# A change to a kernel

A Trainium2 kernel in raw Bass. Each change is traced through the code before it is run; then its result is given, and at the end why.

## The inputs

From the reference program:

~~~python
D_MODEL = 2048
BATCH = 1
SEQ = 256
DEPTH = 1
MIX_WIDTH = D_MODEL
ATT_WIDTH = MIX_WIDTH // 2
HGRN_WIDTH = MIX_WIDTH - ATT_WIDTH
HEAD_DIM = 128
N_ATT_HEADS = ATT_WIDTH // HEAD_DIM
N_KV_GROUPS = 2
HEADS_PER_GROUP = N_ATT_HEADS // N_KV_GROUPS
KV_WIDTH = N_KV_GROUPS * HEAD_DIM
CMP_BLOCK = 32
CMP_STRIDE = 16
SEL_BLOCK = 64
N_SEL = 16
WINDOW = 512
Q_BLOCK = 64
FORCE_BONUS = 1.0e4
ROPE_THETA = 10000.0
HGRN_HEAD_DIM = 128
N_HGRN_HEADS = HGRN_WIDTH // HGRN_HEAD_DIM
HGRN_CHUNK = 64
N_EXPERT_GROUPS = 4
EXPERTS_PER_GROUP = 8
N_EXPERTS = N_EXPERT_GROUPS * EXPERTS_PER_GROUP
EXPERT_TOP_K = 2
D_EXPERT = 512
IN_COLS = ATT_WIDTH + 6 * KV_WIDTH + 3 * N_ATT_HEADS + 4 * HGRN_WIDTH
EPS = 1e-6
kernel_name = 'hybrid_nsa_hgrn2_hmoe_block'
_drawn_inputs = setup_inputs
def setup_inputs(seed: int = 0) -> dict:
    key = jax.random.key(seed)
    ks = jax.random.split(key, 32)
    f32 = jnp.float32
    def nrm(k, shape, scale):
        return jax.random.normal(k, shape, f32) * scale
    L, D = DEPTH, D_MODEL
    offset = jax.random.randint(ks[2], (BATCH, 1), 0, 1024, dtype=jnp.int32)
    return {
        'x': nrm(ks[0], (BATCH, SEQ, D), 1.0),
        'c': nrm(ks[1], (BATCH, D), 1.0),
        'positions': offset + jnp.arange(SEQ, dtype=jnp.int32)[None, :],
        'w_ada': nrm(ks[3], (L, D, 6 * D), 0.5 * D ** -0.5),
        'b_ada': nrm(ks[4], (L, 6 * D), 0.02),
        'g_pre_mix': 1.0 + nrm(ks[5], (L, D), 0.05),
        'g_post_mix': 1.0 + nrm(ks[6], (L, D), 0.05),
        'g_pre_ffn': 1.0 + nrm(ks[7], (L, D), 0.05),
        'g_post_ffn': 1.0 + nrm(ks[8], (L, D), 0.05),
        'w_in': nrm(ks[9], (L, D, IN_COLS), D ** -0.5),
        'w_out': nrm(ks[10], (L, MIX_WIDTH, D), MIX_WIDTH ** -0.5),
        'cmp_pe_k': nrm(ks[11], (L, CMP_BLOCK, HEAD_DIM), 0.02),
        'cmp_w1_k': nrm(ks[12], (L, CMP_BLOCK * HEAD_DIM, HEAD_DIM), (CMP_BLOCK * HEAD_DIM) ** -0.5),
        'cmp_w2_k': nrm(ks[13], (L, HEAD_DIM, HEAD_DIM), HEAD_DIM ** -0.5),
        'cmp_pe_v': nrm(ks[14], (L, CMP_BLOCK, HEAD_DIM), 0.02),
        'cmp_w1_v': nrm(ks[15], (L, CMP_BLOCK * HEAD_DIM, HEAD_DIM), (CMP_BLOCK * HEAD_DIM) ** -0.5),
        'cmp_w2_v': nrm(ks[16], (L, HEAD_DIM, HEAD_DIM), HEAD_DIM ** -0.5),
        'hgrn_lb_logits': nrm(ks[17], (L + 1, HGRN_WIDTH), 0.5),
        'hgrn_g_norm': 1.0 + nrm(ks[18], (L, HGRN_WIDTH), 0.05),
        'w_group': nrm(ks[19], (L, D, N_EXPERT_GROUPS), D ** -0.5),
        'b_group': nrm(ks[20], (L, N_EXPERT_GROUPS), 0.01),
        'w_router': nrm(ks[21], (L, D, N_EXPERTS), D ** -0.5),
        'b_router': nrm(ks[22], (L, N_EXPERTS), 0.01),
        'w_gate': nrm(ks[23], (L, N_EXPERT_GROUPS, EXPERTS_PER_GROUP, D, D_EXPERT), D ** -0.5),
        'w_up': nrm(ks[24], (L, N_EXPERT_GROUPS, EXPERTS_PER_GROUP, D, D_EXPERT), D ** -0.5),
        'w_down': nrm(ks[25], (L, N_EXPERT_GROUPS, EXPERTS_PER_GROUP, D_EXPERT, D), D_EXPERT ** -0.5),
    }
def setup_inputs(seed=0):
    import zlib
    import numpy as np
    out = dict(_drawn_inputs(seed))
    spreads = {}
    factors = {'g_post_ffn': 3.885,
     'cmp_pe_k': 64.0,
     'cmp_pe_v': 8.0,
     'b_group': 3.158,
     'b_router': 6.414}
    for name, (base, spread) in spreads.items():
        noise = np.random.default_rng([zlib.crc32(name.encode()), seed]).standard_normal(out[name].shape)
        drawn = base * np.exp(spread * noise) if base else spread * noise
        out[name] = jnp.asarray(drawn.astype(out[name].dtype))
    for name, factor in factors.items():
        out[name] = (out[name] * factor).astype(out[name].dtype)
    return out
~~~

## The kernel

This version passes the check below. Parts that the changes do not touch are left out, as marked.

~~~python
from contextlib import ExitStack
import numpy as np
import concourse.bass as bass
from concourse import mybir
ALU = mybir.AluOpType
ACT = mybir.ActivationFunctionType
AX = mybir.AxisListType.X
F32 = mybir.dt.float32
I32 = mybir.dt.int32
U32 = mybir.dt.uint32
P = 128
D = 2048
S = 256
TT = S // P
KT = D // P
# ... lines 16 to 19 left out
KVG = 2
BLK = 512
NC_CMP = 15
CMP_LEN, CMP_STRIDE = 32, 16
# ... lines 24 to 28 left out
SCALE = float(HD) ** -0.5
# ... lines 30 to 33 left out
ADA_BLOCKS = 6 * D // BLK
COL_V_SLC, COL_HQ, COL_HI = 1792, 2584, 4632
COL_GATES = 2560
N_GATES = 3 * NH
TQ, TKC, TVC, THQ, THF, TKS, TKW = 0, 8, 10, 12, 20, 28, 30
LEVELS = [128, 64, 32, 16, 8, 4, 2, 1]
ROPE_TILES = [(TKC, 5), (0, 1), (2, 2), (4, 3), (6, 4), (TKS, 7), (TKW, 9)]
REC_AFTER = {1: (0, 0), 2: (0, 4), 4: (1, 0), 5: (1, 4)}
OUT_BANKS = [(3, 4), (5, 6), (0, 1), (2, 7)]
# ... lines 43 to 54 stand in the diff
    [("first", q, 1) for q in (0, 2)],
]
# ... lines 57 to 62 stand in the diff
LAST_COLS = (0, 2, 1, 3)
V_C, V_BADA, V_GPRE1 = 0, 16, 112
V_LB0, V_LB1, V_PEK, V_PEV, V_ROWS = 0, 8, 16, 48, 80
def constant_table():
    t = np.zeros((P, C_COLS), np.float32)
    r = np.arange(P)
    t[:, C_ID:C_ID + P] = np.eye(P)
    t[:, C_NEG:C_NEG + P] = np.where(r[None, :] > r[:, None], NEG, 0.0)
    t[:, C_UP:C_UP + P] = r[:, None] < r[None, :]
    j, i = (r % 32)[:, None], np.arange(32)[None, :]
    for n, s in enumerate([16, 8, 4, 2, 1]):
# ... lines 74 to 85 left out
    inv = (np.float32(10000.0) ** (-np.arange(0, HD, 2, dtype=np.float32) / np.float32(HD))).astype(np.float32)
    t[:, C_INVF] = np.concatenate([inv, inv])
    return t
STAGES = {
    "tensor_stages": ["vectors_T0", "vectors_T1", "gates_mm", "gates_sum", "cmp_hid", "cmp_out", "cmp_scores", "rec",
                      "pcT", "router_bias", "logits0", "logits1", "ranks", "over_sum"],
    "scalar_stages": ["silv_ready", "silc_ready", "x_sd", "shift_row", "lb_exp", "trig", "hq_taken", "gates_ready", "cmp_silu", "pc_exp",
# ... lines 93 to 99 stand in the diff
                      "pre_scaled", "pre_rows", "gate2_sum", "gate2_row"],
}
STAGE_OF = {name: (sem, n + 1) for sem, names in STAGES.items() for n, name in enumerate(names)}
class Signal:
    def __init__(self, sem):
        self.sem = sem
# ... lines 106 to 110 left out
        self.last = None
    def do(self, ins, sig=None):
        sig = sig or self.own
        ins.then_inc(sig.sem, 1)
        sig.n = sig.n + 1
        self.last = (sig, sig.n)
    def settle(self):
        sig, n = self.last
        self.eng.wait_ge(sig.sem, n)
def block_kernel(nc, a, out):
    late_sums = nc.dram_tensor("late_sums", [4 * KT, P], F32, kind="Internal").ap()
    late_rows = nc.dram_tensor("late_rows", [4 * KT, P], F32, kind="Internal").ap()
    with ExitStack() as ctx:
# ... lines 124 to 126 left out
        def sig(name):
            if name in STAGE_OF:
                stages, n = STAGE_OF[name]
                counted = sig(stages)
                assert counted.n == n - 1, name
                return counted
            if name not in sems:
                sems[name] = Signal(ctx.enter_context(nc.semaphore(name)))
            return sems[name]
        def wait(eng, name, n=1):
            if name in STAGE_OF:
                name, n = STAGE_OF[name]
            eng.wait_ge(sig(name).sem, n)
        def inc(ins, name):
            counted = sig(name)
            ins.then_inc(counted.sem, 1)
            counted.n = counted.n + 1
        ring = sb("ring", [P, HB, 8, BLK])
        RX = sb("RX", [P, 4096])
        RH = sb("RH", [P, 4096])
        RT = sb("RT", [P, 32, 256])
        RN = sb("RN", [P, 5120])
        RG = sb("RG", [P, 2, D])
        cst = sb("cst", [P, C_COLS])
        vec = sb("vec", [P, 2, P])
        vrow = RN[:, 0:256].rearrange("p (a b) -> p a b", a=2)
        wide = sb("wide", [P, 2 * BLK])
        part = wide[:, 0:BLK]
        head_sums = [wide[:, :], RN[:, 3584:4608]]
        silv = sb("silv", [P, KT])
        mod = sb("mod", [P, 6 * KT])
        ones = sb("ones", [P, P])
        st = sb("st", [P, 64])
        gts = sb("gts", [P, TT, N_GATES])
        aff = sb("aff", [P, 4, KT])
# ... lines 162 to 168 left out
        hT = RH[:, :].rearrange("p (k t) -> p k t", k=KT)
        ident = cst[:, C_ID:C_ID + P]
# ... lines 171 to 205 left out
        y_square, x2_square = RN[:, 1024:1024 + BLK], RN[:, 3072:3072 + D]
# ... lines 207 to 219 left out
        rows = RG[:, 0, :]
# ... lines 221 to 230 left out
        bank = [ctx.enter_context(nc.psum_tensor(f"bank{i}", [P, BLK], F32)) for i in range(8)]
# ... lines 232 to 236 left out
        def landed(eng, name):
            s, n = PLACE[name]
            eng.wait_ge(sig(f"landed{s}").sem, 16 * sum(TRANSFERS[s][0:n + 1]))
        def free(ins, name):
            ins.then_inc(sig(f"freed{PLACE[name][0]}").sem, 1)
        def used(eng, name):
            s, n = PLACE[name]
# ... lines 244 to 247 left out
        def flat(name):
            s = PLACE[name][0]
# ... lines 250 to 252 left out
        def rows_of(name, k, n):
            return flat(name)[:, 0:k * n].rearrange("p (k c) -> p k c", k=k)
        @block.sync
        def _(sp):
            def send(name, src):
                s, n = PLACE[name]
                if n:
                    sp.wait_ge(sig(f"freed{s}").sem, n)
                sp.dma_start(rows_of(name, src.shape[1], src.shape[2]), src).then_inc(sig(f"landed{s}").sem, 16)
            ada, win, wout = a["w_ada"], a["w_in"], a["w_out"]
            ada_k = ada.rearrange("(k p) c -> p k c", p=P)
# ... lines 264 to 276 stand in the diff
                c0 = {"S0": 0, "S1": 512, "S2": 1024, "S3": 1536, "S4": 2048, "HIa": COL_HI, "HIb": COL_HI + 512,
                      "HGa": COL_HI + 1024, "HGb": COL_HI + 1536}[name]
                send((name, h), win_k[:, 8 * h:8 * h + 8, c0:c0 + BLK])
            def late(n):
                w, r = n // 4, n % 4
                send(("ada", n), ada_k[:, 4 * r:4 * r + 4, 2 * D + 1024 * w:2 * D + 1024 * (w + 1)])
            def out_half(n, h):
# ... lines 284 to 294 stand in the diff
            late(0)
            block_half("S0", 1)
            late(1)
            late(2)
            block_half("S1", 0)
            late(3)
# ... lines 301 to 318 left out
            send("w1v", w1(a["cmp_w1_v"]))
            sp.wait_ge(sig("products").sem, 8)
# ... lines 321 to 331 left out
            wait(sp, "pc_ready")
# ... lines 333 to 363 left out
            for s in (1, 0, 2, 4, 3, 5):
                wait(sp, f"freed{s}", len(SLOT_LOADS[s]))
                sp.dma_start(dst_of(s), expert_halves(0)[s]).then_inc(sig(f"expert_landed{s}").sem, 16)
            used(sp, ("out", 3, 1))
            wait(sp, "rows_sent", 16 * 8)
            wait(sp, "x_permuted1")
            odd = [w.rearrange("p k c -> p (k c)") for w in ODD]
            sp.dma_start(AHEAD.rearrange("p k c -> p (k c)"), expert_halves(1)[2]).then_inc(sig("ahead_landed").sem, 16)
            sp.wait_ge(sig("x2_ready").sem, 8)
            sp.dma_start(odd[1], expert_halves(1)[1]).then_inc(sig("odd_landed1").sem, 16)
            wait(sp, "logits1")
            sp.dma_start(odd[0], expert_halves(1)[0]).then_inc(sig("odd_landed0").sem, 16)
            def first_halves(e, q):
                pieces = expert_halves(e + 2)
                for s in range(2):
                    sp.wait_ge(sig("expert_used").sem, e * HB + (s + 1))
                    dst, name = (odd[s], f"odd_landed{s}") if q else (dst_of(s), f"expert_landed{s}")
                    sp.dma_start(dst, pieces[s]).then_inc(sig(name).sem, 16)
            def next_piece(e, s, used_of):
                sp.wait_ge(sig("expert_used").sem, used_of * HB + (s + 1))
                sp.dma_start(dst_of(s), expert_halves(e)[s]).then_inc(sig(f"expert_landed{s}").sem, 16)
# ... lines 385 to 397 left out
            wait(sp, "flag_ready")
            over = nc.sync.value_load(flag[0:1, 0:1], min_val=0, max_val=2 * S)
            wait(sp, "expert_used", NE * HB)
            with sp.If(over > 0):
                with sp.Fori(0, NE) as e:
                    sp.wait_ge(sig("dense_used").sem, e + 1)
                    for s, src in enumerate(expert_halves(e)):
                        sp.dma_start(dst_of(s), src).then_inc(sig(f"dense_landed{s}").sem, 16)
                    for s in range(HB):
                        sp.wait_ge(sig(f"dense_landed{s}").sem, e * 16 + 16)
                    sp.sem_inc(sig("dense_here").sem, 1)
            with sp.Else():
                sp.nop()
            for name, n, tt, c0, c1 in (("out_ready", 1, 0, 0, 1024), ("out_ready", 2, 1, 0, 1024), ("pool_out", 1, 0, 1024, D),
                                        ("out_ready", 3, 1, 1024, 1536), ("out_ready", 4, 1, 1536, D)):
                sp.wait_ge(sig(name).sem, n)
                sp.dma_start(out[tt * P:(tt + 1) * P, c0:c1], x_t[:, tt, c0:c1]).then_inc(sig("stored").sem, 16)
            sp.wait_ge(sig("stored").sem, 80)
        @block.tensor
        def _(pe):
            mm = nc.tensor.matmul
            tr = nc.tensor.transpose
            pe.wait_ge(sig("consts_in").sem, 16)
            wait(pe, "vectors0_in", 16 * 3)
            inc(tr(bank[0][:, 0:P], vrow[:, 0, :], ident), "vectors_T0")
            def transpose_tokens(ready, src, tag):
                wait(pe, ready)
                for m in range(8):
                    if m >= 4:
                        wait(pe, f"{tag}_copied{m % 2}", (m - 4) // 2 + 1)
                    for j in range(4):
                        k, tt = 2 * m + j // 2, j % 2
                        last = tr(bank[1 + m % 4][:, j * P:(j + 1) * P], src[:, tt, k * P:(k + 1) * P], ident)
                    last.then_inc(sig(f"{tag}_T").sem, 1)
            def first_mod(rs):
# ... lines 433 to 459 stand in the diff
                last.then_inc(sig("late_sums").sem, 1)
# ... lines 461 to 489 stand in the diff
            for r in range(4):
                for j in range(4):
                    k = 4 * r + j
                    last = mm(bank[4][32 * j:32 * j + 32, 0:S], wg24[:, k, :], hT[:, k, :], start=r == 0, stop=r == 3,
                              skip_group_check=True)
            inc(last, "gates_mm")
            landed(pe, "hq")
            for k in range(KT):
                last = mm(bank[3][:, 0:S], rows_of("hq", KT, P)[:, k, :], hT[:, k, :], start=k == 0, stop=k == KT - 1)
                if k == 11:
                    wait(pe, "gates_copied")
                    for tt in range(TT):
                        done = mm(bank[4][:, 256 + 32 * tt:256 + 32 * tt + N_GATES], gsum[:, tt * P:(tt + 1) * P],
                                  cst[:, C_SUM:C_SUM + N_GATES], start=True, stop=True)
                    inc(done, "gates_sum")
            free(last, "hq")
            def feature_steps(name, ks):
                for k in ks:
                    if k % 8 == 0:
                        landed(pe, (name, k // 8))
                    w = rows_of((name, k // 8), 8, BLK)[:, k % 8, :]
                    for m in range(4):
                        last = mm(bank[PAIR[name][m // 2]][:, (m % 2) * S:(m % 2 + 1) * S], w[:, m * P:(m + 1) * P], hT[:, k, :],
                                  start=k == 0 and m % 2 == 0, stop=k == KT - 1, skip_group_check=True)
                    if k % 8 == 7:
                        free(last, (name, k // 8))
            def key_value_steps(name, ks):
                b, b2 = PAIR[name]
                for k in ks:
                    if k % 8 == 0:
                        landed(pe, (name, k // 8))
                    w = rows_of((name, k // 8), 8, BLK)[:, k % 8, :]
                    for m in range(2):
                        mm(bank[b][:, m * S:(m + 1) * S], w[:, m * P:(m + 1) * P], hT[:, k, :],
                           start=k == 0 and m == 0, stop=k == KT - 1, skip_group_check=True)
                    for tt in range(TT):
                        last = mm(bank[b2][:, tt * S:(tt + 1) * S], hT[:, k, tt * P:(tt + 1) * P], w[:, 2 * P:4 * P],
                                  start=k == 0 and tt == 0, stop=k == KT - 1, skip_group_check=True)
                    if k % 8 == 7:
                        free(last, (name, k // 8))
            def token_steps(name, ks):
                for k in ks:
                    if k % 8 == 0:
                        landed(pe, (name, k // 8))
                    w = rows_of((name, k // 8), 8, BLK)[:, k % 8, :]
                    for tt in range(TT):
                        hk = hT[:, k, tt * P:(tt + 1) * P]
# ... lines 537 to 542 left out
                    if name == "HIb" and k == 14:
                        inc(score, "cmp_scores")
                    if k % 8 == 7:
                        free(last, (name, k // 8))
            def level(n):
# ... lines 548 to 562 left out
                elif s == 64:
                    for tt in range(TT):
                        for h in range(NH):
                            t0 = tt * P
                            last = mm(bank[5][64 * tt:64 * tt + 64, h * 64:(h + 1) * 64], zh[:, h, t0:t0 + 64], zh[:, h, t0 + 64:t0 + P],
                                      start=True, stop=True, skip_group_check=True)
                elif s == 32:
                    for h in range(NH):
                        for tt in range(TT):
                            for q in range(2):
                                t0 = tt * P + q * 64
                                last = mm(bank[3][64 * q:64 * q + 32, (tt * NH + h) * 32:(tt * NH + h + 1) * 32],
                                          zh[:, h, t0:t0 + 32], zh[:, h, t0 + 32:t0 + 64], start=True, stop=True,
                                          skip_group_check=True)
                else:
                    for h in range(NH):
                        for tt in range(TT):
                            for q in range(4):
                                t0 = tt * P + q * 32
                                kk = kT[:, h, t0:t0 + 32] if s == 0 else zh[:, h, t0:t0 + 32]
                                qq = RT[:, THQ + h, t0:t0 + 32] if s == 0 else zh[:, h, t0:t0 + 32]
                                last = mm(bank[4 + n % 2][32 * q:32 * q + 32, (tt * NH + h) * 32:(tt * NH + h + 1) * 32],
                                          kk, qq, start=True, stop=True, skip_group_check=True)
# ... lines 586 to 632 left out
            wait(pe, "cmp_part")
# ... lines 634 to 646 left out
            wait(pe, "kc_ready")
            wait(pe, "vc_ready")
# ... lines 649 to 696 left out
            wait(pe, "decay_ready")
# ... lines 698 to 901 left out
            def pair(p, gather_next, scatter_last=True):
                for q in range(2):
# ... lines 904 to 910 left out
                    for k in range(KT):
# ... lines 912 to 915 left out
                        if k == 12 and first:
                            wait(pe, "over_counted")
                            inc(mm(bank[7][:, 192:193], ones[:, :], rt[:, 200:201], start=True, stop=True), "over_sum")
# ... lines 919 to 933 left out
                        for s in range(2):
                            n = 2 * (k // 8) + s
                            w = AHEAD if ahead and n == 2 else ODD[n] if q == 1 and n < 2 else ring[:, n, :, :]
                            last = mm(bank[0][64 * s:64 * s + 64, :], tokT[:, k, q * CAP:(q + 1) * CAP],
                                      w[:, k % 8, :], start=k == 0, stop=k == KT - 1, skip_group_check=True)
# ... lines 939 to 948 left out
                    if q == 1:
                        pe.wait_ge(sig("ohw").sem, p + 1)
                        for tt in range(TT):
                            last = tr(bank[7][:, tt * P:(tt + 1) * P], ohw[:, tt, :], ident)
                        last.then_inc(sig("ohwT").sem, 1)
                    pe.wait_ge(sig("hidden").sem, e + 1)
                    for f in range(4):
                        last = tr(bank[1][:, f * P:(f + 1) * P], hid[:, f:4 * P:4], ident)
# ... lines 957 to 963 left out
                    for k in range(4):
# ... lines 965 to 967 left out
                        for n in (0, 2, 1, 3):
                            last = mm(bank[2 + n % 2][64 * (n // 2):64 * (n // 2) + 64, :], hidT[:, k * CAP:(k + 1) * CAP],
                                      wdn[:, n * BLK:(n + 1) * BLK], start=k == 0, stop=k == 3, skip_group_check=True)
# ... lines 971 to 978 left out
            with pe.If(over > 0):
# ... lines 980 to 983 left out
                for tt in range(TT):
                    for c in range(4):
# ... lines 986 to 989 left out
                        for j in range(4):
                            k = 4 * c + j
                            last = tr(bank[2 + i % 2][:, j * P:(j + 1) * P], x_t[:, tt, k * P:(k + 1) * P], ident)
# ... lines 993 to 995 left out
                with pe.Fori(0, NE) as e:
                    pe.wait_ge(sig("dense_here").sem, e + 1)
                    for tt in range(TT):
# ... lines 999 to 1005 left out
                        for f in range(4):
                            last = tr(bank[2][:, f * P:(f + 1) * P], dhid[:, f:4 * P:4], ident)
# ... lines 1008 to 1021 left out
        def _(act):
# ... lines 1023 to 1025 left out
            for name, r0 in (("c", V_C), ("b_ada", V_BADA), ("g_pre_mix", V_GPRE1)):
                act.dma_start(vrow[r0:r0 + a[name].shape[0], 0, :], a[name]).then_inc(sig("vectors0_in").sem, 16)
            act.dma_start(cst[:, :], a["consts"]).then_inc(sig("consts_in").sem, 16)
# ... lines 1029 to 1032 left out
            do(fn(silv[:, :], vec[:, 0, V_C:V_C + KT], ACT.Silu), sig("silv_ready"))
            wait(act, "silc_zero")
            do(fn(silc[:, :, 0], vec[:, 0, V_C:V_C + KT], ACT.Silu), sig("silc_ready"))
            for tt in range(TT):
                wait(act, f"x_in{tt}", 16)
                do(fn(RH[:, tt * D:(tt + 1) * D], x_t[:, tt, :], ACT.Square, accum_out=st[:, tt:tt + 1]), sig("x_squares"))
            wait(act, "x_var")
            do(fn(st[:, 4:6], st[:, 2:4], ACT.Sqrt), sig("x_sd"))
            for m in range(0, 8, 2):
                wait(act, "x1_T", m + 1)
# ... lines 1043 to 1057 stand in the diff
                        do(fn(sinT[half_, :], sin_angle[half_, :], ACT.Sin, scale=sign))
                    do(fn(cosT[:, :], cos_angle, ACT.Sin), sig("trig"))
            act.wait_ge(sig("forget_full").sem, 1)
            for b in range(4):
                do(fn(RT[:, THF + 2 * b:THF + 2 * b + 2, :], bank[3 + b][:, :], ACT.Sigmoid), sig("head_taken"))
            used(act, ("first", 3, 1))
            for b in range(3):
# ... lines 1065 to 1067 left out
            wait(act, "forget_ready")
            do(fn(fT, fT, ACT.Ln), sig("forget_log"))
            used(act, "hq")
# ... lines 1071 to 1073 left out
            def send_row(w, src):
                wait(act, "late_sums", w + 1)
                do(fn(late_sum[w][:, 0:S], src, ACT.Copy), sig("rows_taken"))
# ... lines 1077 to 1084 left out
            def take(name, half_, dst):
                if half_ == 0:
                    used(act, (name, 1))
                do(fn(dst, bank[PAIR[name][half_]][:, :], ACT.Copy), sig("block_taken"))
# ... lines 1089 to 1108 left out
            def turn(n):
# ... lines 1110 to 1114 left out
                for half_, other in ((slice(0, 64), slice(64, P)), (slice(64, P), slice(0, 64))):
                    do(fn(bank[5 - n % 2][half_, :].rearrange("p (a t) -> p a t", a=2), RT[other, c0:c0 + 2, :], ACT.Copy),
                       sig("turned") if half_.start else None)
# ... lines 1118 to 1128 left out
            do(fn(cmps, cmps, ACT.Exp, scale=SCALE), sig("pc_exp"))
# ... lines 1130 to 1132 left out
            for tt in range(TT):
                do(fn(orec[:, tt, 0:BLK], bank[3 + 2 * tt][:, :], ACT.Copy), sig(f"rec_taken{tt}"))
            def exps(h):
                for br in range(2):
# ... lines 1137 to 1140 left out
                    for tt in range(TT):
                        c0, n = (0, P) if tt == 0 else (P, 2 * P)
                        s0 = 24 + 12 * (h % 2) + 2 * br + tt
                        do(fn(probs[:, h % 2, br, c0:c0 + n], bank[b][:, c0:c0 + n], ACT.Exp, bias=st[:, s0:s0 + 1],
                              scale=SCALE, accum_out=st[:, s0 + 4:s0 + 5]), sig("exps") if tt else None)
            def gate_taken(unit):
# ... lines 1147 to 1151 left out
                do(fn(htok[:, 2 + unit // 2, tt, :], bank[2][:, :], ACT.Copy), sig("gate_taken"))
            send_row(3, bank[0][:, S:2 * S])
            exps(0)
            for h in range(NH):
# ... lines 1156 to 1161 left out
                if h > 0:
# ... lines 1163 to 1165 left out
                    do(fn(RT[:, TQ + h - 1, :], bank[0][:, 0:S], ACT.Copy), sig("oT_copied"))
                wait(act, "probsT0", h + 1)
                do(fn(probsT[:, h % 2, 0, :], bank[1][:, 0:384], ACT.Copy), sig("probsT_copied0"))
# ... lines 1169 to 1177 left out
            do(fn(RT[:, TQ + NH - 1, :], bank[0][:, 0:S], ACT.Copy), sig("oT_copied"))
# ... lines 1179 to 1183 left out
            for tt in range(TT):
                wait(act, "recT", 4 * tt + 2)
                do(fn(RT[:, THQ:THQ + 4, tt * P:(tt + 1) * P],
                      bank[OUT_BANKS[2 + tt][0]][:, :].rearrange("p (h t) -> p h t", h=4), ACT.Copy), sig("recT_copied"))
# ... lines 1188 to 1234 left out
            def expert_act(p, q, last=False):
                e = p * 2 + q
                if last:
                    act.wait_ge(sig("expert_used").sem, e * HB + 3)
                    fn(sil[0:64, :], bank[0][64:128, :], ACT.Copy).then_inc(sig("gate_half").sem, 1)
# ... lines 1240 to 1245 left out
                if q == 1:
                    act.wait_ge(sig("ohwT").sem, p + 1)
                    fn(ohwT, bank[7][:, 0:S], ACT.Copy).then_inc(sig("ohwT_copied").sem, 1)
                if not last:
                    act.wait_ge(sig("hiddenT").sem, e + 1)
                    fn(hidT.rearrange("p (f s) -> p f s", f=4), bank[1][:, :].rearrange("p (f s) -> p f s", f=4)[:, :, 0:CAP],
                       ACT.Copy).then_inc(sig("hiddenT_copied").sem, 1)
                else:
                    act.wait_ge(sig("hiddenT").sem, e + 1)
                    fn(sil[:, 0:4 * CAP].rearrange("p (f s) -> p f s", f=4), bank[1][:, :].rearrange("p (f s) -> p f s", f=4)[:, :, CAP:P],
                       ACT.Copy).then_inc(sig("half_copied").sem, 1)
                act.wait_ge(sig("expert_used").sem, e * HB + (5 if last else 6))
                for n in range(2):
                    ins = fn(rows[64 * q:64 * q + 64, n * 1024:n * 1024 + BLK], bank[2][64 * n:64 * n + 64, :], ACT.Copy)
# ... lines 1260 to 1278 left out
            do(fn(st[:, 12:13], ones[:, 0:1], ACT.Sqrt))
            for i in range(8):
# ... lines 1281 to 1284 left out
                if i == 7:
                    act.wait_ge(sig("gained").sem, 4)
                    act.wait_ge(sig("first_rstd").sem, 1)
                    do(fn(x_t[:, 0, 1024:D], x_t[:, 0, 1024:D], ACT.Copy, scale=st[:, 8:9]), sig("first_scaled"))
# ... lines 1289 to 1292 left out
        def _(pool):
            inc(nc.gpsimd.memset(silc[:, :, :], 0.0), "silc_zero")
            inc(nc.gpsimd.memset(ones[:, :], 1.0), "ones_ready")
            inc(nc.gpsimd.memset(wg24[:, :, :], 0.0), "wg_zero")
            for name, r0 in (("lb0", V_LB0), ("lb1", V_LB1), ("cmp_pe_k", V_PEK), ("cmp_pe_v", V_PEV)):
                pool.dma_start(vrow[r0:r0 + a[name].shape[0], 1, :], a[name]).then_inc(sig("vectors1_in").sem, 16)
# ... lines 1299 to 1308 left out
            inc(nc.gpsimd.memset(at[:, :, :], 0.0), "at_zero")
            wait(pool, "oT", NH)
            pre, g1, g2 = slice(0, 2 * KT), slice(2 * KT, 3 * KT), slice(4 * KT, 5 * KT)
            nc.gpsimd.memset(row_gain[pre, :], 1.0)
            inc(nc.gpsimd.memset(row_one[pre, :], 0.0), "row_ones")
# ... lines 1314 to 1318 left out
            inc(nc.gpsimd.tensor_tensor(row_sum[g1, :], row_sum[g1, :], row_bias[g1, :], ALU.add), "gate1_sum")
            wait(pool, "gate1_sum")
            inc(nc.gpsimd.tensor_tensor(row_sum[g1, :], row_sum[g1, :], row_gain[g1, :], ALU.mult), "gate1_row")
# ... lines 1322 to 1329 left out
            pool.dma_start(RG[:, 0, :], late_rows[0:KT, :].rearrange("(o k) p -> o (k p)", o=1).to_broadcast([P, D]))\
# ... lines 1331 to 1342 left out
            inc(nc.gpsimd.tensor_tensor(row_sum[pre, :], row_sum[pre, :], row_bias[pre, :], ALU.add), "pre_sum")
            wait(pool, "pre_sum")
            inc(nc.gpsimd.tensor_tensor(row_sum[pre, :], row_sum[pre, :], row_gain[pre, :], ALU.mult), "pre_scaled")
            wait(pool, "pre_scaled")
            inc(nc.gpsimd.tensor_tensor(row_sum[pre, :], row_sum[pre, :], row_one[pre, :], ALU.add), "pre_rows")
# ... lines 1348 to 1350 left out
            for n, row in ((2, 2 * KT), (3, KT)):
                src = late_rows[row:row + KT, :].rearrange("k c -> (k c)").rearrange("(p b) -> p b", b=KB)
                pool.dma_start(aff[:, n, :], src).then_inc(sig("aff2_in").sem, 16)
# ... lines 1354 to 1356 left out
            inc(nc.gpsimd.tensor_tensor(row_sum[g2, :], row_sum[g2, :], row_bias[g2, :], ALU.add), "gate2_sum")
            wait(pool, "gate2_sum")
            inc(nc.gpsimd.tensor_tensor(row_sum[g2, :], row_sum[g2, :], row_gain[g2, :], ALU.mult), "gate2_row")
# ... lines 1360 to 1362 left out
            pool.dma_start(RG[:, 1, :], late_rows[3 * KT:4 * KT, :].rearrange("(o k) p -> o (k p)", o=1).to_broadcast([P, D]))\
# ... lines 1364 to 1371 left out
            for c0 in (1024, 1536):
                ins = nc.gpsimd.tensor_tensor(x_t[:, 0, c0:c0 + BLK], x_t[:, 0, c0:c0 + BLK], y[:, 0, c0:c0 + BLK], ALU.add)
            ins.then_inc(sig("pool_out").sem, 1)
        @block.vector
        def _(dve):
            lane = Lane(dve, sig("dve_steps"))
            do, settle = lane.do, lane.settle
            v = nc.vector
            ts, tt_op, stt = v.tensor_scalar, v.tensor_tensor, v.scalar_tensor_tensor
            def step(ins, name=None):
                do(ins, sig(name) if name else None)
# ... lines 1383 to 1395 stand in the diff
                    else:
                        ins = stt(acc_q, w[:, k, :], c, acc_q, ALU.mult, ALU.add)
                    if k < 3:
                        step(ins)
                    else:
                        free(ins, ("head", q, r))
                        used(dve, ("head", q, r))
                if r == 3:
                    dve.sem_inc(sig("part_ready").sem, 1)
            def wide_quarter(n):
# ... lines 1406 to 1412 stand in the diff
                w = rows_of(("ada", n), 4, 2 * BLK)
                for k in range(4):
                    c = silv[:, 4 * r + k:4 * r + k + 1]
                    if r == 0 and k == 0:
                        ins = ts(acc_w, w[:, k, :], c, None, ALU.mult)
                    else:
                        ins = stt(acc_w, w[:, k, :], c, acc_w, ALU.mult, ALU.add)
                    if k < 3:
                        step(ins)
                    else:
                        free(ins, ("ada", n))
                        used(dve, ("ada", n))
                if r == 3:
# ... lines 1426 to 1440 stand in the diff
            step(ts(angf, angf, cst[:, C_INVF:C_INVF + 1], None, ALU.mult))
            for dst, quarter, shift in ((sin_angle, 0.0, 0.0), (cos_angle, 0.25, float(np.pi / 2))):
                step(ts(turns, angf, float(1.0 / (2 * np.pi)), quarter, ALU.mult, ALU.add))
                step(v.tensor_copy(turni, turns))
                step(v.tensor_copy(turns, turni))
                step(stt(dst, turns, -TWO_PI_HI, angf, ALU.mult, ALU.add))
                step(stt(dst, turns, -TWO_PI_MID, dst, ALU.mult, ALU.add))
                step(stt(dst, turns, -TWO_PI_LO, dst, ALU.mult, ALU.add))
                step(ts(dst, dst, shift, PI_SAFE, ALU.add, ALU.min))
                step(ts(dst, dst, -PI_SAFE, None, ALU.max), "angles" if quarter else None)
            wait(dve, "x_squares", 2)
            step(ts(st[:, 2:4], st[:, 0:2], 1.0 / D, EPS, ALU.mult, ALU.add), "x_var")
            wait(dve, "x_sd")
            step(v.reciprocal(st[:, 6:8], st[:, 4:6]))
            for tt in range(TT):
                do(ts(x_t[:, tt, :], x_t[:, tt, :], st[:, 6 + tt:7 + tt], None, ALU.mult), sig("xn_ready") if tt else None)
            for m in range(1, 8, 2):
                wait(dve, "x1_T", m + 1)
                do(v.tensor_copy(hT[:, 2 * m:2 * m + 2, :], bank[1 + m % 4][:, :]), sig("x1_copied1"))
            wait(dve, "vectors_T1")
            do(v.tensor_copy(vec[:, 1, 0:V_ROWS], bank[7][:, 0:V_ROWS]), sig("vec_ready1"))
            used(dve, ("head", 0, 3))
            do(v.tensor_copy(wide[:, BLK:2 * BLK], bank[6][:, :]), sig("part_ready"))
# ... lines 1464 to 1479 stand in the diff
            step(v.reciprocal(lbc[:, 2, :], lbc[:, 2, :]))
            step(tt_op(lb, lb, lbc[:, 2, :], ALU.mult))
            step(ts(lb1, lb, -1.0, 1.0, ALU.mult, ALU.add))
            wait(dve, "gates_mm")
            do(v.tensor_copy(gsum, bank[4][:, 0:S]), sig("gates_copied"))
            fT = RT[:, THF:THF + NH, :]
            for h in range(NH):
                if h % 2 == 0:
                    wait(dve, "head_taken", h // 2 + 1)
                do(ts(fT[:, h, :], fT[:, h, :], lb1[:, h:h + 1], lb[:, h:h + 1], ALU.mult, ALU.add))
            settle()
            step(ts(kT[:, :, :], fT, -1.0, 1.0, ALU.mult, ALU.add), "forget_ready")
            wide_quarter(0)
            wait(dve, "forget_log")
            for h in range(NH):
                do(v.tensor_tensor_scan(out=fT[:, h, :], data0=ones[:, 0:1].broadcast_to([P, S]), data1=fT[:, h, :],
# ... lines 1496 to 1520 left out
            def products(n):
# ... lines 1522 to 1538 left out
                else:
                    c0 = C_LEV + 32 * (n - 3)
                    mask = cst[:, c0:c0 + 32].rearrange("p (o i) -> p o i", o=1).broadcast_to([P, 16, 32])
                    src = bank[4 + n % 2][:, :].rearrange("p (m i) -> p m i", m=16)
                    dst = (acc if n == 3 else acc_new).rearrange("p (m i) -> p m i", m=16)
                    step(tt_op(dst, src, mask, ALU.mult), "products_used")
# ... lines 1545 to 1561 left out
            for tt in range(TT):
                for q in range(4):
                    c0 = tt * S + 32 * q
                    do(v.tensor_copy(at[32 * q:32 * q + 32, :, c0:c0 + 32],
                                     acc[32 * q:32 * q + 32, tt * 256:(tt + 1) * 256].rearrange("p (h i) -> p h i", h=NH)),
                       sig("decay_ready") if tt and q == 3 else None)
# ... lines 1568 to 1580 left out
            for w, (src, pe0) in enumerate(((TKC, V_PEK), (TVC, V_PEV))):
                dst = blocks[:, w * 1024:(w + 1) * 1024].rearrange("p (q g c) -> p q g c", q=CMP_LEN, g=KVG)
                step(v.memset(dst[:, :, :, NC_CMP:16], 0.0))
                for g in range(KVG):
                    strided = RT[:, src + g, :].rearrange("p (c q) -> p q c", q=CMP_STRIDE)
                    for hf in range(2):
                        pos = vec[:, 1, pe0 + 16 * hf:pe0 + 16 * hf + 16].rearrange("p (q o) -> p q o", o=1)\
                            .broadcast_to([P, CMP_STRIDE, NC_CMP])
                        do(tt_op(dst[:, 16 * hf:16 * hf + 16, g, 0:NC_CMP], strided[:, :, hf:hf + NC_CMP], pos, ALU.add),
# ... lines 1590 to 1595 left out
            used(dve, "w1v")
            do(v.tensor_copy(cpart, bank[3][:, 0:2 * P]), sig("cmp_part"))
# ... lines 1598 to 1601 left out
            do(v.tensor_copy(kcT[:, :, :], bank[3][:, 448:480].rearrange("p (g c) -> p g c", g=KVG)), sig("kc_ready"))
            do(v.tensor_copy(vc4[:, :, :], bank[3][:, 0:2 * P].rearrange("p (g c) -> p g c", g=KVG)), sig("vc_ready"))
# ... lines 1604 to 1862 left out
            with dve.If(over > 0):
                for tt in range(TT):
                    ts(x_t[:, tt, :], x_t[:, tt, :], rstd2[:, tt:tt + 1], None, ALU.mult).then_inc(sig("dense_x").sem, 1)
# ... lines 1866 to 1953 left out
~~~

## The check

Each version is built for the chip and then run in the instruction-level simulator with its race detector on. The run must end, and the outputs must be finite and agree with the reference within bounds. A version can fail by a data race, a semaphore race, a deadlock, NaN or inf, wrong values, a read of memory that it has not written, or a refusal by the build. The simulator fills memory that was never written with NaN and refuses most reads of bytes that still belong to an earlier tile. The race detector takes semaphore waits and drains, with what follows from them, as order. Queue order serves between TensorE's matmuls and transposes, except in the row-tile case below; on another engine it does not order a compute instruction's write after an earlier compute instruction's read, whatever the distance. It also counts as data races, when nothing orders them, two engines on one PSUM bank and 32-partition quadrant, reads included; two matmuls from different row tiles of one tiling mode into one bank and quadrant; and two Pool instructions in which different Q7 cores both read or both write the same 16 partitions, the cores being counted from each operand's start partition. A wait on an engine's compute instruction covers its earlier compute instructions. Most reads of SBUF or PSUM bytes last written under another tensor's name are refused, padding included.

## Change 1, to the kernel above

~~~diff
--- before.py
+++ after.py
@@ -43,12 +43,12 @@
 PAIR = {"S0": (0, 1), "S1": (2, 7), "S2": (0, 1), "S3": (2, 7), "S4": (0, 1), "HIa": (2, 7), "HIb": (0, 1)}
 HALVES = [(name, h) for name in ("S0", "S1", "S2", "S3", "S4", "HIa", "HIb", "HGa") for h in range(2)]
 SLOT_LOADS = [
-    [("head", q, 0) for q in range(4)] + ["hq"] + [("ada", n) for n in range(1, 12, 2)] + ["w1v"]
+    [("head", c, 0) for c in range(5)] + ["hq"] + [("ada", n) for n in range(1, 12, 2)] + ["w1v"]
     + [("ada", n) for n in range(15, 32, 2)],
-    [("head", q, 1) for q in range(4)] + [("ada", n) for n in range(0, 13, 2)] + [("ada", 13)]
+    [("head", c, 1) for c in range(5)] + [("ada", n) for n in range(0, 13, 2)] + [("ada", 13)]
     + [("ada", n) for n in range(14, 32, 2)],
-    [("head", q, 2) for q in range(4)] + HALVES[0::2] + [("out", 0, 0), ("out", 2, 0)],
-    [("head", q, 3) for q in range(4)] + HALVES[1::2] + [("out", 1, 0), ("out", 2, 1)],
+    [("head", c, 2) for c in range(5)] + HALVES[0::2] + [("out", 0, 0), ("out", 2, 0)],
+    [("head", c, 3) for c in range(5)] + HALVES[1::2] + [("out", 1, 0), ("out", 2, 1)],
     [("first", q, 0) for q in (1, 3)] + [("HGb", 0), ("out", 0, 1), ("out", 3, 0)],
     [("first", q, 1) for q in (1, 3)] + ["w1k", ("HGb", 1), ("out", 1, 1), ("out", 3, 1)],
     [("first", q, 0) for q in (0, 2)],
@@ -57,6 +57,9 @@
 TRANSFERS = [[2 if name[0] == "head" else 1 for name in names] for names in SLOT_LOADS]
 PLACE = {name: (slot, n) for slot, names in enumerate(SLOT_LOADS) for n, name in enumerate(names)}
 HEAD_TILES = 15
+CHUNKS = [(0, 4), (4, 4), (8, 4), (12, 2), (14, 2)]
+BY_DVE = [k0 + i for k0, n in CHUNKS for i in range(n // 2)]
+BY_ACT = [k0 + i for k0, n in CHUNKS for i in range(n // 2, n)]
 HEAD_COL = COL_HQ + 128
 C_ID, C_NEG, C_UP, C_LEV, C_CNEG, C_C01, C_IOTA, C_SUM, C_INVF = 0, 128, 256, 384, 576, 608, 640, 704, 864
 C_TWO, C_COLS = 865, 901
@@ -93,7 +96,7 @@
                       "rec_squares", "rec_sd", "g_silu", "x_permuted0", "x_permuted1", "y_sd0", "x2_squares0", "x2_sd0", "y_sd1", "x2_squares1", "x2_sd1",
                       "route_exp", "ysum_sd0", "ysum_sd1"],
     "vector_stages": ["vec_ready0", "angles", "x_var", "xn_ready", "vec_ready1", "aff1_0", "aff1_1", "lb_logits", "aff1_2",
-                      "aff1_3", "gates_copied", "forget_ready", "decay_ready", "cmp_part", "kc_ready", "vc_ready",
+                      "aff1_3", "aff1_4", "gates_copied", "forget_ready", "decay_ready", "cmp_part", "kc_ready", "vc_ready",
                       "cmp_masked", "pc_shifted", "pc_ready", "pcT_copied", "rec_var",
                       "router_folded", "y_var0", "x2_var0", "y_var1", "x2_var1", "chosen", "group_shift", "over_counted", "over_read", "ysum_var0", "ysum_var1"],
     "gpsimd_stages": ["silc_zero", "ones_ready", "wg_zero", "at_zero", "row_ones", "gate1_sum", "gate1_row", "pre_sum",
@@ -264,13 +267,17 @@
             win_k = win.rearrange("(k p) c -> p k c", p=P)
             def w1(w):
                 return w.rearrange("(q p) o -> p q o", p=P)
-            def head(q, r):
-                s, n = PLACE[("head", q, r)]
+            def head(c, r):
+                s, n = PLACE[("head", c, r)]
+                k0, w = CHUNKS[c][0], CHUNKS[c][1] * P
                 if n:
                     sp.wait_ge(sig(f"freed{s}").sem, n)
-                for m in range(2):
-                    sp.dma_start(rows_of(("head", q, r), 4, 2 * BLK)[:, :, m * BLK:(m + 1) * BLK],
-                                 ada_k[:, 4 * r:4 * r + 4, m * D + BLK * q:m * D + BLK * (q + 1)]).then_inc(sig(f"landed{s}").sem, 16)
+                dst = rows_of(("head", c, r), 4, 2 * w)
+                for rows, landing in ([(range(0, 4), f"landed{s}")] if r < 3 else [(range(0, 2), f"landed{s}"), (range(2, 4), "head_end")]):
+                    j0, j1 = rows[0], rows[-1] + 1
+                    for m in range(2):
+                        sp.dma_start(dst[:, j0:j1, m * w:(m + 1) * w],
+                                     ada_k[:, 4 * r + j0:4 * r + j1, m * D + k0 * P:m * D + k0 * P + w]).then_inc(sig(landing).sem, 16)
             def first(q, h):
                 send(("first", q, h), win_k[:, 4 * q + 2 * h:4 * q + 2 * h + 2, HEAD_COL:HEAD_COL + HEAD_TILES * P])
             def block_half(name, h):
@@ -284,11 +291,11 @@
                 send(("out", n, h), wout.rearrange("(k p) c -> p k c", p=P)[:, 8 * h:8 * h + 8, BLK * n:BLK * (n + 1)])
             head(0, 0)
             sp.wait_ge(sig("small_loads_sent").sem, 1)
-            for q in range(4):
+            for c in range(5):
                 for r in range(4):
-                    if q or r:
-                        head(q, r)
-                for h in range(2):
+                    if c or r:
+                        head(c, r)
+                for q, h in [(c, 0), (c, 1)] if c < 3 else [(3, c - 3)]:
                     first(q, h)
             send("hq", win_k[:, :, COL_HQ:COL_HQ + P])
             block_half("S0", 0)
@@ -433,27 +440,31 @@
                 for r in rs:
                     landed(pe, ("head", 0, r))
                     w = rows_of(("head", 0, r), 4, 2 * BLK)
-                    for m in range(2):
-                        for j in range(4):
+                    for js, m in [(range(4), 0), (range(4), 1)] if r < 3 else [(range(2), 0), (range(2), 1), (range(2, 4), 0), (range(2, 4), 1)]:
+                        if js[0] == 2:
+                            wait(pe, "head_end", 32)
+                        for j in js:
                             last = mm(bank[5 + m][32 * j:32 * j + 32, :], silc[:, 4 * r + j, :], w[:, j, m * BLK:(m + 1) * BLK],
                                       start=r == 0, stop=r == 3, skip_group_check=True)
                     free(last, ("head", 0, r))
-            def head_columns(q):
-                if q > 0:
-                    wait(pe, "mod_copied", q)
-                if q == 0:
-                    wait(pe, "vectors1_in", 16 * 4)
-                    inc(tr(bank[7][:, 0:V_ROWS], vrow[0:V_ROWS, 1, :], ident[0:V_ROWS, 0:V_ROWS]), "vectors_T1")
-                    wait(pe, "vec_ready1")
-                pe.wait_ge(sig("part_ready").sem, q + 1)
-                if q == 0:
+            def constant_products(n, first_chunk=False):
+                for _ in range(n):
+                    mm(bank[0 if first_chunk else 7][:, S + 64:2 * S], ident, cst[:, C_UP:C_UP + 192], start=first_chunk, stop=True,
+                       skip_group_check=True)
+            def head_columns(c):
+                k0, n = CHUNKS[c]
+                if c > 0:
+                    wait(pe, "mod_copied", c)
+                    constant_products((16, 8, 0, 0)[c - 1])
+                pe.wait_ge(sig("part_ready").sem, c + 1)
+                if c == 0:
                     wait(pe, "shift_row")
-                for j in range(8):
-                    last = mm(bank[7][:, S + 8 * q + j:S + 8 * q + j + 1], head_sums[q % 2][:, j * P:(j + 1) * P], ones[:, 0:1], start=q == 0, stop=True,
+                for j in range(2 * n):
+                    last = mm(bank[7][:, S + 2 * k0 + j:S + 2 * k0 + j + 1], head_sums[c % 2][:, j * P:(j + 1) * P], ones[:, 0:1], start=c == 0, stop=True,
                               skip_group_check=True)
                 last.then_inc(sig("column_sums").sem, 1)
             def late_row(w, out):
-                pe.wait_ge(sig("part_ready").sem, 4 + w + 1)
+                pe.wait_ge(sig("part_ready").sem, 5 + w + 1)
                 for j in range(4):
                     last = mm(out[32 * j:32 * j + 32, :], ones[:, 0:32], late_sum[w][:, j * S:(j + 1) * S], start=True, stop=True,
                               skip_group_check=True)
@@ -461,29 +472,37 @@
             wait(pe, "silc_ready")
             first_mod(range(0, 2))
             transpose_tokens("xn_ready", x_t, "x1")
+            wait(pe, "vectors1_in", 16 * 4)
+            inc(tr(bank[7][:, 0:V_ROWS], vrow[0:V_ROWS, 1, :], ident[0:V_ROWS, 0:V_ROWS]), "vectors_T1")
             first_mod(range(2, 4))
             wait(pe, "ones_ready")
+            wait(pe, "vec_ready1")
+            constant_products(5, True)
             head_columns(0)
-            for q in range(4):
-                wait(pe, "h_act", q + 1)
-                wait(pe, "h_dve", q + 1)
-                for kk in range(4):
-                    k, h = 4 * q + kk, kk // 2
-                    if kk % 2 == 0:
+            constant_products(10, True)
+            for c in range(5):
+                k0, nk = CHUNKS[c]
+                for k in range(k0, k0 + nk):
+                    q, h = k // 4, k % 4 // 2
+                    if k in BY_DVE:
+                        wait(pe, "h_dve", BY_DVE.index(k) + 1)
+                    else:
+                        wait(pe, "h_act", BY_ACT.index(k) + 1)
+                    if k % 2 == 0:
                         landed(pe, ("first", q, h))
                     w = rows_of(("first", q, h), 2, HEAD_TILES * P)
                     tiles = list(range(HEAD_TILES))
                     if k == KT - 1:
                         tiles = tiles[7:] + tiles[:7]
                     for n, t in enumerate(tiles):
-                        if n == 8 and kk == 3 and q < 3:
-                            head_columns(q + 1)
+                        if c < 4 and k == k0 + nk - 1 and n == (8, 8, 1, 8)[c]:
+                            head_columns(c + 1)
                         half_ = bank[(t - 1) // 2][:, (t - 1) % 2 * S:((t - 1) % 2 + 1) * S] if t else bank[7][:, 0:S]
-                        last = mm(half_, w[:, kk % 2, t * P:(t + 1) * P], hT[:, k, :],
+                        last = mm(half_, w[:, k % 2, t * P:(t + 1) * P], hT[:, k, :],
                                   start=k == 0 and (t == 0 or t % 2 == 1), stop=k == KT - 1, skip_group_check=True)
                         if k == KT - 1 and t == HEAD_TILES - 1:
                             last.then_inc(sig("forget_full").sem, 1)
-                    if kk % 2 == 1:
+                    if k % 2 == 1:
                         free(last, ("first", q, h))
             pe.wait_ge(sig("small_w_in").sem, 16)
             pe.wait_ge(sig("head_taken").sem, 2)
@@ -1043,15 +1062,14 @@
                 do(fn(hT[:, 2 * m:2 * m + 2, :], bank[1 + m % 4][:, :], ACT.Copy), sig("x1_copied0"))
             used(act, ("head", 0, 3))
             do(fn(wide[:, 0:BLK], bank[5][:, :], ACT.Copy), sig("shift_row"))
-            for q in range(4):
-                wait(act, "column_sums", q + 1)
-                do(fn(mod[:, 0:2 * KT].rearrange("p (n k) -> p n k", n=2)[:, :, 4 * q:4 * q + 4],
-                      bank[7][:, S + 8 * q:S + 8 * q + 8].rearrange("p (n k) -> p n k", n=2), ACT.Copy), sig("mod_copied"))
-                wait(act, f"aff1_{q}")
-                for k in (4 * q, 4 * q + 1):
-                    do(fn(hT[:, k, :], hT[:, k, :], ACT.Identity, bias=aff[:, 1, k:k + 1], scale=aff[:, 0, k:k + 1]),
-                       sig("h_act") if k % 4 else None)
-                if q == 1:
+            for c, (k0, nk) in enumerate(CHUNKS):
+                wait(act, "column_sums", c + 1)
+                do(fn(mod[:, 0:2 * KT].rearrange("p (n k) -> p n k", n=2)[:, :, k0:k0 + nk],
+                      bank[7][:, S + 2 * k0:S + 2 * k0 + 2 * nk].rearrange("p (n k) -> p n k", n=2), ACT.Copy), sig("mod_copied"))
+                wait(act, f"aff1_{c}")
+                for k in range(k0 + nk // 2, k0 + nk):
+                    do(fn(hT[:, k, :], hT[:, k, :], ACT.Identity, bias=aff[:, 1, k:k + 1], scale=aff[:, 0, k:k + 1]), sig("h_act"))
+                if c == 1:
                     wait(act, "lb_logits")
                     do(fn(lbc[:, 0:2, :], lbc[:, 0:2, :], ACT.Exp), sig("lb_exp"))
                     for half_, sign in ((slice(0, 64), -1.0), (slice(64, P), 1.0)):
@@ -1383,13 +1401,16 @@
                 settle()
             wait(dve, "vectors_T0")
             do(v.tensor_copy(vec[:, 0, :], bank[0][:, 0:P]), sig("vec_ready0"))
-            def head_quarter(q, r):
-                acc_q = head_sums[q % 2]
+            def head_piece(q, r):
+                n = 2 * CHUNKS[q][1] * P
+                acc_q = head_sums[q % 2][:, 0:n]
                 if r == 0 and q > 1:
                     wait(dve, "column_sums", q - 1)
                 landed(dve, ("head", q, r))
-                w = rows_of(("head", q, r), 4, 2 * BLK)
+                w = rows_of(("head", q, r), 4, n)
                 for k in range(4):
+                    if r == 3 and k == 2:
+                        wait(dve, "head_end", 32 * (q + 1))
                     c = silv[:, 4 * r + k:4 * r + k + 1]
                     if r == 0 and k == 0:
                         ins = ts(acc_q, w[:, k, :], c, None, ALU.mult)
@@ -1406,7 +1427,7 @@
                 w_, r = n // 4, n % 4
                 acc_w = late_sum[w_]
                 if r == 0 and w_ == 0:
-                    wait(dve, "column_sums", 4)
+                    wait(dve, "column_sums", 5)
                 if r == 0 and w_ >= 2:
                     wait(dve, "rows_sent", 16 * (w_ - 1))
                 landed(dve, ("ada", n))
@@ -1426,15 +1447,15 @@
                     dve.sem_inc(sig("part_ready").sem, 1)
             bada = vec[:, 0, V_BADA:V_BADA + 6 * KT]
             def first_affine(q):
+                k0, nk = CHUNKS[q]
                 wait(dve, "mod_copied", q + 1)
-                k = slice(4 * q, 4 * q + 4)
-                k2 = slice(KT + 4 * q, KT + 4 * q + 4)
+                k = slice(k0, k0 + nk)
+                k2 = slice(KT + k0, KT + k0 + nk)
                 do(tt_op(aff[:, 1, k], mod[:, k], bada[:, k], ALU.add))
                 step(tt_op(aff[:, 0, k], mod[:, k2], bada[:, k2], ALU.add))
-                step(stt(aff[:, 0, k], aff[:, 0, k], 1.0, vec[:, 0, V_GPRE1 + 4 * q:V_GPRE1 + 4 * q + 4], ALU.add, ALU.mult), f"aff1_{q}")
-                for kk in (4 * q + 2, 4 * q + 3):
-                    do(ts(hT[:, kk, :], hT[:, kk, :], aff[:, 0, kk:kk + 1], aff[:, 1, kk:kk + 1], ALU.mult, ALU.add),
-                       sig("h_dve") if kk % 4 == 3 else None)
+                step(stt(aff[:, 0, k], aff[:, 0, k], 1.0, vec[:, 0, V_GPRE1 + k0:V_GPRE1 + k0 + nk], ALU.add, ALU.mult), f"aff1_{q}")
+                for kk in range(k0, k0 + nk // 2):
+                    do(ts(hT[:, kk, :], hT[:, kk, :], aff[:, 0, kk:kk + 1], aff[:, 1, kk:kk + 1], ALU.mult, ALU.add), sig("h_dve"))
             wait(dve, "positions_in", 16)
             angf, turns, turni = RG[:, 0, 0:S], RG[:, 0, S:2 * S], RG[:, 0, 2 * S:3 * S].bitcast(I32)
             step(v.tensor_copy(angf, posi))
@@ -1464,16 +1485,16 @@
             first_affine(0)
             wait(dve, "silv_ready")
             for r in range(4):
-                head_quarter(1, r)
+                head_piece(1, r)
             first_affine(1)
             l0, l1 = vec[:, 1, V_LB0:V_LB0 + NH], vec[:, 1, V_LB1:V_LB1 + NH]
             lb, lb1 = lbc[:, 0, :], lbc[:, 1, :]
             step(tt_op(lbc[:, 2, :], l0, l1, ALU.max))
             step(tt_op(lb, l0, lbc[:, 2, :], ALU.subtract))
             step(tt_op(lb1, l1, lbc[:, 2, :], ALU.subtract), "lb_logits")
-            for q in range(2, 4):
+            for q in range(2, 5):
                 for r in range(4):
-                    head_quarter(q, r)
+                    head_piece(q, r)
                 first_affine(q)
             wait(dve, "lb_exp")
             step(tt_op(lbc[:, 2, :], lb, lb1, ALU.add))
~~~

### Trace

1. Hunks in order.
   - SLOT_LOADS: slots 0 to 3 hold five "head" loads instead of four.
   - CHUNKS, BY_DVE and BY_ACT are new tables.
   - `"aff1_4"` joins vector_stages.
   - Sync `head` takes chunk widths, and r=3 signals a new semaphore `head_end`. The send loop runs five chunks and interleaves `first`.
   - `first_mod` splits r=3 in two. `constant_products` is new, on banks 0 and 7. `head_columns` is per chunk, and `late_row` counts from 5.
   - The tensor main loop is per chunk, with vectors_T1 moved earlier.
   - ACT's mod copy and Identity are per chunk, and DVE's pieces and affine are per chunk.
   - `column_sums` 4 becomes 5.

2. Tables. BY_DVE = 0,1,4,5,8,9,12,14. BY_ACT = 2,3,6,7,10,11,13,15. Together these are all 16 k. DVE runs `range(k0, k0 + nk // 2)` and ACT `range(k0 + nk // 2, k0 + nk)`, each `do` adding one, so `BY_DVE.index(k) + 1` is the exact count. At k=0 the wait is h_dve 1, at k=11 h_act 6, at k=15 h_act 8.

3. Shapes and layout. For c=0, w=512 and dst is [P,4,1024], 4096 floats, the whole slot (8*512). For c=3, w=256, and 4*512 = 2048 fit. DVE reads `rows_of(("head", q, r), 4, n)` with n = 2*2*128 = 512, the same view. Columns 0:w come from shift (m=0, source k0*P), and w:2w from scale (source D + k0*P). Sum j therefore lands in column S+2k0+j, and ACT's `"p (n k) -> p n k", n=2` puts shift in mod[k0..] and scale in mod[16+k0..]. For chunk 4, columns 284..287 go to mod 14,15,30,31. The affine slices agree. The name `rows` is local to `head`, so the RG view is untouched.

4. Can `landed3` or `head_end` be met by the wrong increments? For r=3 two DMAs add 32 to landed3, matching the 2 in TRANSFERS, and two add 32 to head_end. Chunk 1's r=3 is sent only after `freed3` reaches 1. That comes from the last matmul of first_mod(r=3), issued after `wait(pe, "head_end", 32)`. Chunk 2's is sent after DVE's free, which follows `32 * (q + 1)` = 64. Every chunk's 32 has thus fully arrived before the next begins. The Trainium skill's DMA page says only the full count means that all data landed, and each wait asks for a full count. DVE reads rows k=0,1 after landed3 and rows 2,3 after head_end, while the late DMAs write only rows 2 and 3: no overlap.

5. `first_mod` at r=3: quadrants j=0,1 for both m, then j=2,3. Each (j, m) still gets one matmul per r, with start at r=0. Order among accumulations into one quadrant does not change.

6. Send order against waits, by hand.
   - head(1,r) needs freed r = 1, from first_mod.
   - head(2,r) needs 2, from DVE piece 1.
   - first(2,0) needs freed6 = 1, after k=1. first(2,1) needs k=3, which contains head_columns(1) and needs piece 1, already sent.
   - head(3,*) needs piece 2. Its r=0 waits column_sums 1, long since met.
   - first(3,0) needs k=5 done.
   - head(4,*) needs piece 3, whose first wait is column_sums 2, at k=3.
   - first(3,1) needs k=7, which holds head_columns(2) and part_ready 3, from piece 2.
   - hq needs freed0 = 5, from piece 4, which waits column_sums 3, at k=7.

   No send waits on something sent later.

7. Engine cycle: DVE runs piece(q), then first_affine(q), which waits mod_copied q+1. That needs column_sums q+1, from head_columns(q) in chunk q-1's last k (3, 7, 11, 13), which needs h_dve and h_act of chunk q-1, mod_copied q, and part_ready q+1 from piece(q), ahead of first_affine(q) on DVE. ACT stops at c=1 for lb_logits, which DVE issues right after first_affine(1). The stage order aff1_0, aff1_1, lb_logits, aff1_2, aff1_3, aff1_4, gates_copied is the emission order, so the builder's assertion holds. No cycle.

8. Halves of hT changed engine. Formerly ACT copied even m (k=0,1) and also scaled those; now DVE scales k=0,1, and ACT scales k=2,3, which DVE copied. Is that ordered? DVE's `ts` follows `wait(dve, "mod_copied", q + 1)`, an ACT instruction after ACT's x1 copies. ACT's Identity follows `wait(act, f"aff1_{c}")`, a DVE step after DVE's x1 copies. A wait on an engine's compute instruction covers its earlier compute instructions, so both directions close. For k=13 (ACT's own copy) and k=14 (DVE's own), the same waits cover self-order.

9. head_sums alternate. Piece 2 reuses `wide` after column_sums 1, piece 3 reuses RN after 2, piece 4 reuses `wide` after 3, which is head_columns(2) finished. The late rows start after column_sums 5. part_ready: 1 from the wide copy, then 2 to 5, so late w waits 6+w, matching `5 + w + 1`. Where late_sum lies is left out.

10. Bank 0 in constant_products: columns 320:512, start=True. The earlier reader is DVE's vec_ready0 copy; the matmuls follow `wait(pe, "vec_ready1")`, later in the same stage count. Operands: ident and cst columns 256:448, inside C_COLS and loaded under consts_in. At k=0, t=1 has start and clears the whole bank's bits, and t=2 then overwrites, so the leftover data does not enter the sums.

11. Bank 7 in constant_products: start=False, after k=0 t=0 with start cleared the bank's bits. Columns 320:512 are overwritten, then accumulated, finite. Column sums reach 287 at most, and t=0 uses 0:256, so the ranges are disjoint. The c>0 sums also find their bits clear and overwrite: the PSUM page's first-in-bank idiom with disjoint columns.

12. Does PE touch bank 7 while ACT reads it? After head_columns(c+1), at n=8 or n=1, the rest of that k has no t=0. The next k is k0 of the next chunk, in BY_DVE, and h_dve there follows mod_copied. The constant products follow `wait(pe, "mod_copied", c)`. DVE's vec_ready1 read of columns 0:80 precedes head_columns(0) by the moved wait. At k=15 t=0 comes late, with no sums pending.

13. vectors_T1 moved ahead of first_mod(2,4): it needs only Pool's DMAs, and DVE waits vectors_T1 before `used(dve, ("head", 0, 3))`, so no circle. tensor_stages order holds. One semaphore, head_end, is added; the total is partly left out, against 256 in the Trainium skill.

14. Weighing: no fault is found in the printed lines. The riskiest new access is the swapped hT halves, closed by the `mod_copied` and `aff1_{c}` waits; next is bank 7's constant products, closed by `wait(pe, "mod_copied", c)`. The residue is hidden users of `wide`, which chunk 4 now holds longer, and the unseen semaphore total. The forecast is a pass.

Verdict before the run: it passes the check (chance of passing: 87 in 100).

### Result

The version passed the check. It also gave the right result on a Trainium2 chip.

## Why change 1 passed

A near version failed with a data race:

~~~text
PsumBankConflict: PSUM bank conflict (core 0): Activation READ(bank7) and the earlier PE WRITE(bank7) both use PSUM bank 7, partitions 0-31, and nothing orders them: the earlier instruction is PE instruction #88 and engine Activation is only synchronized with PE instructions through #79.
Prior Instruction I-811 :  PE Matmult out=[dt.float32@bank7_set+320:[[512, 128], [1, 192]]] in=[dt.float32@cst_set+256:[[901, 128], [1, 192]], dt.float32@cst_set:[[901, 128], [1, 128]]] start_tensor_calc=False stop_tensor_calc=True tile_size=(128, 128) tile_position=(0, 0) 
[cut]
~~~

From that version to this one:

~~~diff
--- before.py
+++ after.py
@@ -448,11 +448,13 @@
                                       start=r == 0, stop=r == 3, skip_group_check=True)
                     free(last, ("head", 0, r))
-            def constant_products(n):
+            def constant_products(n, first_chunk=False):
                 for _ in range(n):
-                    mm(bank[7][:, S + 64:2 * S], ident, cst[:, C_UP:C_UP + 192], start=False, stop=True, skip_group_check=True)
+                    mm(bank[0 if first_chunk else 7][:, S + 64:2 * S], ident, cst[:, C_UP:C_UP + 192], start=first_chunk, stop=True,
+                       skip_group_check=True)
             def head_columns(c):
                 k0, n = CHUNKS[c]
                 if c > 0:
                     wait(pe, "mod_copied", c)
+                    constant_products((16, 8, 0, 0)[c - 1])
                 pe.wait_ge(sig("part_ready").sem, c + 1)
                 if c == 0:
@@ -476,7 +478,7 @@
             wait(pe, "ones_ready")
             wait(pe, "vec_ready1")
-            constant_products(5)
+            constant_products(5, True)
             head_columns(0)
-            constant_products(10)
+            constant_products(10, True)
             for c in range(5):
                 k0, nk = CHUNKS[c]
@@ -494,6 +496,5 @@
                         tiles = tiles[7:] + tiles[:7]
                     for n, t in enumerate(tiles):
-                        if c < 4 and k == k0 + nk - 1 and n == (8, 8, 0, 8)[c]:
-                            constant_products((16, 8, 0, 0)[c])
+                        if c < 4 and k == k0 + nk - 1 and n == (8, 8, 1, 8)[c]:
                             head_columns(c + 1)
                         half_ = bank[(t - 1) // 2][:, (t - 1) % 2 * S:((t - 1) % 2 + 1) * S] if t else bank[7][:, 0:S]
~~~

The easiest place to break is bank 7. `head_columns(c)` writes its sums there, and ACT reads them back through `bank[7][:, S + 2 * k0:S + 2 * k0 + 2 * nk]` after `wait(act, "column_sums", c + 1)`. Until `mod_copied` reaches c+1, any further PE write to bank 7 is unordered against that read. The columns being disjoint does not help: the check's stated rule counts two engines on one bank and quadrant, reads included, and the PSUM page reports a hardware error for it.

In the near version `constant_products(10)` ran right after `head_columns(0)` with bank 7 fixed. The message names a matmul at `bank7_set+320`, which is S + 64, with `cst_set+256` (C_UP), instruction #88. ACT was synchronized only through #79. Counting the printed PE transposes and matmuls from one, 1 + 16 + 32 + 1 + 16 + 5 + 8 = 79, so #79 is the last column sum of `head_columns(0)` and #88 is the ninth of those ten.

This version sends them to bank 0 through `bank[0 if first_chunk else 7]`. The later ones follow `wait(pe, "mod_copied", c)`, before that chunk's sums. The trigger at k=11 moved from n == 0 to n == 1, so t=0, also in bank 7, precedes `head_columns(3)`; that the old trigger alone fails is not run. Afterwards PE returns to bank 7 at the next chunk's first k, whose `h_dve` follows `mod_copied`.

The trace in hindsight. The forecast was right. Step 12 decided it: it asked whether PE touches bank 7 while ACT reads, and closed it for the trigger points n=8 and n=1 and for the later constant products. Step 10 placed the first-chunk products in bank 0 but did not say that this is what keeps the ten after `head_columns(0)` out of ACT's read.



Steps 9, 13 and 14 left doubts on lines left out: where `late_sum` lies, other users of `wide`, and the semaphore total. The pass settles these for the simulator, and the right result on the chip is reported separately.

To carry over. When filler or reordered matmuls are added near a PSUM bank that another engine is reading, check by bank and quadrant, not by column, that each one falls before the producing increment or after the reader's completion signal.
